# A change to a kernel

A Trainium2 kernel in raw Bass. Each change is traced through the code before it is run; then its result is given, and at the end why.

## The inputs

From the reference program:

~~~python
D_MODEL = 1024
BATCH = 1
SEQ = 512
DEPTH = 2
N_A_LAYERS = DEPTH // 2
N_B_LAYERS = DEPTH - N_A_LAYERS
EPS = 1e-6
CHUNK = 128
A_WIDTH = 2 * D_MODEL
A_GROUP_WIDTH = 256
A_GROUPS = A_WIDTH // A_GROUP_WIDTH
HEAD_DIM = 128
DILATED_GROUPS = ((128, 1), (512, 4), (2048, 16))
N_GROUPS = len(DILATED_GROUPS)
Q_HEADS_PER_GROUP = D_MODEL // HEAD_DIM
KV_HEADS_PER_GROUP = 2
Q_PER_KV = Q_HEADS_PER_GROUP // KV_HEADS_PER_GROUP
N_Q_HEADS = N_GROUPS * Q_HEADS_PER_GROUP
N_KV_HEADS = N_GROUPS * KV_HEADS_PER_GROUP
B_WIDTH = Q_HEADS_PER_GROUP * HEAD_DIM
BAND = 128
DEPTH_2 = 1
HEAD_DIM_2 = 64
FOX_HEADS = 8
DIFF_HEADS = 4
FOX_WIDTH = FOX_HEADS * HEAD_DIM_2
DIFF_WIDTH = DIFF_HEADS * 2 * HEAD_DIM_2
MIX_WIDTH = FOX_WIDTH + DIFF_WIDTH
IN_WIDTH = 3 * FOX_WIDTH + FOX_HEADS + 3 * DIFF_WIDTH
D_FF = ((8 * D_MODEL // 3 + 255) // 256) * 256
BLOCK_Q = 128
_drawn_inputs = setup_inputs
def setup_inputs(seed=0):
    out = dict(first_inputs(seed))
    for name, value in second_inputs(seed + 1).items():
        if name != "x":
            out[name + "_2"] = value
    return out
def setup_inputs(seed=0):
    import zlib
    import numpy as np
    out = dict(_drawn_inputs(seed))
    spreads = {}
    factors = {'a_ada_b': 8.0,
     'a_norm_g': 4.894,
     'a_sgu_g': 8.0,
     'a_b_spatial': 8.0,
     'kv_ada_b': 8.0,
     'kv_norm_g': 8.0,
     'k_norm_g': 8.0,
     'b_ada_b': 8.0,
     'b_norm_g': 8.0,
     'b_q_norm_g': 8.0,
     'ln1_g_2': 42.424,
     'ln2_g_2': 42.761,
     'b_f_2': 192.487,
     'fox_qk_g_2': 59.235,
     'diff_qk_g_2': 64.0,
     'diff_lam_2': 3.196,
     'diff_norm_g_2': 200.0}
    for name, (base, spread) in spreads.items():
        noise = np.random.default_rng([zlib.crc32(name.encode()), seed]).standard_normal(out[name].shape)
        drawn = base * np.exp(spread * noise) if base else spread * noise
        out[name] = __import__('jax').numpy.asarray(drawn.astype(out[name].dtype))
    for name, factor in factors.items():
        out[name] = (out[name] * factor).astype(out[name].dtype)
    return out
~~~

## The kernel

This version passes the check below. Parts that the changes do not touch are left out, as marked.

~~~python
import math
import numpy as np
import concourse.bass as bass
from concourse import mybir
from concourse.alu_op_type import AluOpType as ALU
F32 = mybir.dt.float32
F32R = mybir.dt.float32r
ACT = mybir.ActivationFunctionType
AX = mybir.AxisListType.X
P = 128
TOK = 512
TB = TOK // P
DM = 1024
KT = DM // P
EPS = 1e-6
AW = 2 * DM
AT = AW // P
GROUPS = 8
# ... lines 19 to 56 left out
def constants():
    i, j = np.arange(P)[:, None], np.arange(P)[None, :]
    ident = np.eye(P)
    ones = np.ones((P, P))
    half = np.kron(np.eye(2), np.ones((64, 64)))
# ... lines 62 to 71 left out
    slopes = np.broadcast_to(-np.array(SLOPES_B, np.float32), (P, 24))
    last = np.broadcast_to(np.array([EPS, 0.0, 0.0, 0.0]), (P, 4))
    tiles = [ident, ones, half, causal_t, np.where(d >= 0, d, FAR), np.where(i >= j, 0.0, -FAR), slopes, last]
    return [np.concatenate(part, axis=1).astype(np.float32) for part in (tiles, blocks)]
K_ID, K_ONE, K_HALF, K_TRI, K_DIST, K_MASK = 0, P, 2 * P, 3 * P, 4 * P, 4 * P + TOK
# ... lines 77 to 79 left out
def program(nc, d):
    base = 16512
    top = [base]
    def at(name, shape, off, dt=F32):
        return nc.alloc_sbuf_tensor_at(name, shape, dt, offset=off)
# ... lines 85 to 88 left out
    KB = 1024
# ... lines 90 to 108 left out
    v_sums = at("v_sums", [P, TB, GROUPS], take(128))
# ... lines 110 to 118 left out
    ident, ones, half_ones = consts[:, K_ID:K_ID + P], consts[:, K_ONE:K_ONE + P], consts[:, K_HALF:K_HALF + P]
# ... lines 120 to 132 left out
    big = top[0]
    v = at("v", [P, TB, AW], big)
    y_lo = at("y_lo", [P, TB, AW], big, F32R)
    y_hi = at("y_hi", [P, AT, TOK], big + 32 * KB, F32R)
    ada_up = [at(f"ada_up{s}", [P, 2, DM], big + 8 * KB * s) for s in range(UP)]
    ada_v = [at(f"ada_v{s}", [P, DM], big + 32 * KB + 4 * KB * s) for s in range(4)]
    x_n = at("x_n", [P, KT, TOK], big + 48 * KB)
    h_full = at("h_full", [P, KT, TOK], big + 48 * KB)
    csil = [at("csil0", [P, DM], big + 68 * KB), at("csil1", [P, DM], T[0])]
    ws_t = at("ws_t", [P, GROUPS, P], big + 64 * KB)
    ada_out = [at(f"ada_out{s}", [P, DM], off) for s, off in enumerate((off_ada, off_ada + 4 * KB, big + 64 * KB, big + 68 * KB))]
    b_sp = at("b_sp", [P, GROUPS, P], off_blocks)
    gelu_u = [at(f"gelu_u{s}", [P, TOK], T[2 + s]) for s in range(2)]
    tanh_z = at("tanh_z", [P, TOK], T[4])
    mixed = [at(f"mixed{s}", [P, TOK], T[5 + s]) for s in range(2)]
    v_stage = [at(f"v_stage{s}", [P, TB, P], T[7 + s]) for s in range(2)]
    v_sq = at("v_sq", [P, TB, 256], T[2])
    k_t = at("k_t", [P, NKV, TOK], big)
    v_b = at("v_b", [P, TB, NKV * P], big + 12 * KB)
    hk_hi = at("hk_hi", [P, KT, TOK], big + 24 * KB, F32R)
    hk_lo = at("hk_lo", [P, KT, TOK], big + 40 * KB, F32R)
    yb_hi = at("yb_hi", [P, QH, TOK], big + 24 * KB, F32R)
    yb_lo = at("yb_lo", [P, QH, TOK], big + 40 * KB, F32R)
    q_n = [[at(f"q_n{s}_{n}", [P, TOK], (big + 68 * KB, off_rstd, T[1])[n] if s == 0 else big + (56 + 2 * n) * KB) for n in range(3)]
           for s in range(2)]
    s_b = at("s_b", [P, 768], big + 62 * KB)
    p_t = at("p_t", [P, 768], big + 65 * KB)
    z_b = [at("z_b0", [P, TOK], T[2]), at("z_b1", [P, TOK], T[5])]
    z_t = at("z_t", [P, TOK], T[7])
    yb = at("yb", [P, TOK], T[8])
    blocks = at("blocks", [P, 9, P], off_blocks)
    qk = [[at(f"qk{s}_{n}", [P, TOK], big + (4 * s + n) * 2 * KB) for n in range(4)] for s in range(2)]
# ... lines 165 to 173 stand in the diff
    wf_lo = at("wf_lo", [P, KT, P], big + 60 * KB, F32R)
    gate_abs = at("gate_abs", [8, TOK], T[5])
    gate_exp = at("gate_exp", [8, TOK], T[5])
# ... lines 177 to 183 stand in the diff
    gu_hi = at("gu_hi", [P, FF1, TOK], big, F32R)
    gu_lo = at("gu_lo", [P, FF1, TOK], big + 32 * KB, F32R)
    tanh_g = [at(f"tanh_g{s}", [P, TOK], T[2 + s]) for s in range(2)]
    gu = [at(f"gu{s}", [P, TOK], T[4 + s]) for s in range(2)]
    G = [nc.alloc_psum_tensor(f"acc{n}", [P, TOK], F32) for n in range(4)]
    T0 = nc.alloc_psum_tensor("turn0", [P, TOK], F32)
    T1 = nc.alloc_psum_tensor("turn1", [P, TOK], F32)
    NB = nc.alloc_psum_tensor("norm", [P, TOK], F32)
    AD = nc.alloc_psum_tensor("ada", [P, TOK], F32)
    FIRST_V = ((G[0], T0, G[1], T1), (G[2], AD, G[3], NB))
    def sem(name):
        return nc.alloc_semaphore(name)
    vecs_loaded, consts_loaded, ws_loaded = sem("vecs_loaded"), sem("consts_loaded"), sem("ws_loaded")
    x_loaded = [sem("x_loaded0"), sem("x_loaded1")]
    small_loaded, blocks_loaded, stored = sem("small_loaded"), sem("blocks_loaded"), sem("stored")
    w_loaded = [sem("w_loaded0"), sem("w_loaded1")]
    c_loaded, c_spread_in, csil_ready = sem("c_loaded"), sem("c_spread_in"), sem("csil_ready")
    ada_loaded, ada_up_loaded = [sem("ada_loaded0"), sem("ada_loaded1")], [sem(f"ada_up_loaded{s}") for s in range(UP)]
    ada_v_loaded, ada_out_loaded = [sem(f"ada_v_loaded{s}") for s in range(4)], [sem(f"ada_out_loaded{s}") for s in range(4)]
    c2_loaded = sem("c2_loaded")
    w_first_loaded = [sem("w_first_loaded0"), sem("w_first_loaded1")]
    ada_done, mods_ready = sem("ada_done"), sem("mods_ready")
    up_done, up_out, gsa_done = sem("up_done"), sem("up_out"), sem("gsa_done")
    xn_done, one_ready = sem("xn_done"), sem("one_ready")
    hi_done, lo_done = sem("hi_done"), sem("lo_done")
    mm_done, acc_freed, v_gelu_done = sem("mm_done"), sem("acc_freed"), sem("v_gelu_done")
    gains_ready, ws_ready = sem("gains_ready"), sem("ws_ready")
    lam_part, lam_exp, lam_ready = sem("lam_part"), sem("lam_exp"), sem("lam_ready")
    sq_ready, sq_added, qsq_ready = sem("sq_ready"), sem("sq_added"), sem("qsq_ready")
    sum_done, ln_done, y0_done, half_done = sem("sum_done"), sem("ln_done"), sem("y0_done"), sem("half_done")
    newton_done, rstd_done = sem("newton_done"), sem("rstd_done")
    gs_done, hx_done, hhi_done, hlo_done = sem("gs_done"), sem("hx_done"), sem("hhi_done"), sem("hlo_done")
    hx_start = sem("hx_start")
    v_sums_done, v_stat_dve, v_stat_act = sem("v_sums_done"), sem("v_stat_dve"), sem("v_stat_act")
    v_staged, mix_done, mix_freed = sem("v_staged"), sem("mix_done"), sem("mix_freed")
    gelu_done, tanh_done, uz_done = sem("gelu_done"), sem("tanh_done"), sem("uz_done")
    y_done, yhi_done, ylo_done = sem("y_done"), sem("yhi_done"), sem("ylo_done")
    qk_done, s_freed, max_done, exp_done = sem("qk_done"), sem("s_freed"), sem("max_done"), sem("exp_done")
    inv_done, p_ready, turn_done = sem("inv_done"), sem("p_ready"), sem("turn_done")
    pt_act, pt_dve, pv_done = sem("pt_act"), sem("pt_dve"), sem("pv_done")
    z_exp, z_part = sem("z_exp"), sem("z_part")
# ... lines 225 to 231 stand in the diff
    tanhg_done, gz_done, guhi_done, gulo_done = sem("tanhg_done"), sem("gz_done"), sem("guhi_done"), sem("gulo_done")
    N_X0, N_X1, N_K, N_Q, N_X2, N_2 = 0, 1, 2, 8, 32, 33
    N_X3 = N_2 + 20
    def norm2(t, mi):
        return N_2 + 4 * t + max(0, t - 1) + mi
    def norm_d(a):
        return N_2 + (8, 13, 18, 19)[a]
    UNITS2 = [(kind, qb) for qb in range(TB) for kind in (2, 0, 1)]
    def ge(eng, semaphore, value):
        if not isinstance(value, int) or value > 0:
            eng.wait_ge(semaphore, value)
    def next_chunk(u, par):
        return (u, 1) if par == 0 else (u + 1, 0)
    def dilated(tile):
        return tile.rearrange("p (i r) -> p r i", r=4)
    def four(tile):
        return tile.rearrange("p (r i) -> p r i", r=4)
    def s_reads(u):
        before = sum(2 if kind == 2 else 1 for kind, qb in UNITS2[:u])
        return before, before % 2
    block = nc.Block()
    with block:
        @block.sync
        def _(sp):
            weights, ada_weights = d["weights"], d["ada"]
            def load(u, par, used=2048):
                src = weights[bass.ds(2 * u + par, 1), :, 0:used].rearrange("a p n -> p (a n)")
                sp.lower_ap_dma(src)
                ge(sp, lo_done, 2 * u + par - 3)
# ... lines 261 to 340 left out
        def _(pool):
# ... lines 342 to 345 left out
            def stage(j, par):
                ge(pool, mix_done, j - 1)
                nc.gpsimd.tensor_tensor(v_stage[par][:, :, :], v[:, :, bass.ds(j * P, P)],
                                        v_stat[:, 5, :].unsqueeze(2).broadcast_to([P, TB, P]), ALU.mult).then_inc(v_staged, 1)
# ... lines 350 to 379 left out
        def _(act):
            eps_col = consts[:, K_EPS:K_EPS + 1]
            def to_hi(u, par, used=2048):
# ... lines 383 to 385 left out
                nc.scalar.activation(w_hi[par][:, 0:used], w_raw[par][:, 0:used], ACT.Copy).then_inc(hi_done, 1)
            def rstd_start(k, total, count):
                act.wait_ge(sum_done, k + 1)
                ge(act, rstd_done, k)
# ... lines 390 to 406 left out
            act.dma_start(lam_rows[:, :], d["diff_lam_2"][0].rearrange("a b -> (a b)").partition_broadcast(P)).then_inc(small_loaded, 16)
            act.dma_start(bf_col[:, :], d["b_f_2"].rearrange("a h -> h a")).then_inc(small_loaded, 16)
            act.dma_start(wf_raw[:, :, :], d["forget"]).then_inc(small_loaded, 16)
            act.dma_start(csil[1][:, :], d["c_2"][0].partition_broadcast(P)).then_inc(c2_loaded, 16)
# ... lines 411 to 420 left out
            for kt in range(KT):
# ... lines 422 to 428 left out
                nc.scalar.activation(h_hi[:, kt, :], h_full[:, kt, :], ACT.Copy).then_inc(hhi_done, 1)
            act.dma_start(ws_t[:, :, :], d["spatial"]).then_inc(ws_loaded, 16)
            act.dma_start(b_sp[:, :, :], d["a_b_spatial"][0].rearrange("g t -> (g t)").partition_broadcast(P)
                          .rearrange("p (g t) -> p g t", g=GROUPS)).then_inc(small_loaded, 16)
            def v_chunk(u, par, first=False):
                n = 2 * u + par - W_V
                for hb in range(2):
                    act.wait_ge(mm_done, 4 * u + 2 * par + hb + 1)
                    if first:
# ... lines 438 to 445 left out
                    ge(act, v_sums_done, 2 * n + hb - 1)
# ... lines 447 to 469 left out
            def uz_pair(u):
                j = 2 * u - W_UZ
                for par in range(2):
                    to_hi(*next_chunk(u, par))
                    act.wait_ge(mm_done, 4 * u + 2 * par + 1)
                    ge(act, uz_done, j + par - 1)
                    nc.scalar.activation(gelu_u[par][:, :], G[2 * par][:, :], ACT.Gelu_apprx_tanh).then_inc(gelu_done, 1)
                    act.wait_ge(mm_done, 4 * u + 2 * par + 2)
                    ge(act, uz_done, j + par)
                    nc.scalar.activation(tanh_z[:, :], G[2 * par + 1][:, :], ACT.Tanh, scale=0.5).then_inc(tanh_done, 1)
                    act.wait_ge(y_done, j + par + 1)
                    nc.scalar.activation(y_hi[:, j + par, :], mixed[par][:, :], ACT.Copy).then_inc(yhi_done, 1)
# ... lines 482 to 506 left out
            def head(n, p, mho, attend, project):
# ... lines 508 to 519 left out
                def turn_copy(r):
                    act.wait_ge(turn_done, 4 * m + r + 1)
                    nc.scalar.activation(p_t[:, 0:TOK], T0[:, :], ACT.Copy).then_inc(pt_act, 1)
# ... lines 523 to 560 left out
            def out_round(n, p, mho):
                act.wait_ge(head_out, n - 1)
                nc.scalar.activation(yb_hi[:, mho + 4 * p, :], yb[:, :], ACT.Copy).then_inc(ybhi_done, 1)
# ... lines 564 to 572 left out
            for c in range(4):
                if c < 3:
                    to_hi(*divmod(W_OUTB + c + 2, 2))
                else:
                    act.wait_ge(wf_zeroed, 2)
                    act.wait_ge(small_loaded, 64)
                    nc.scalar.activation(wf_hi[:, :, 0:8], wf_raw[:, :, :], ACT.Copy).then_inc(wfhi_done, 1)
                for m in (2 * c, 2 * c + 1):
                    square_x(2, m, 2 * W_OUTB - 15 + m)
            rstd_start(N_X2, NB[:, :], DM)
            h_round(3, SHIFT_1, False, range(1))
            to_hi(*divmod(W_Q2 + 1, 2))
            h_round(3, SHIFT_1, False, range(1, KT))
            act.wait_ge(fg_done, 1)
            nc.scalar.activation(gate_abs[:, :], T0[0:8, :], ACT.Abs, bias=bf_col[:, :]).then_inc(fgate_act, 1)
            act.wait_ge(fgate_act, 1)
            nc.scalar.activation(gate_exp[:, :], gate_abs[:, :], ACT.Exp, scale=-1.0).then_inc(fgate_act, 1)
            act.preload_act_table_set("natural_log")
            act.wait_ge(fgate_act, 2)
            nc.scalar.activation(gate_ln[:, :], gate_exp[:, :], ACT.Ln, bias=ones[0:8, 0:1]).then_inc(fgate_act, 1)
            act.preload_act_table_set("natural_log_exp_and_others")
# ... lines 594 to 600 stand in the diff
            def diff_square(a):
                k = norm_d(a)
                act.wait_ge(pv2_done, 12 * a + 10)
                act.wait_ge(sum_done, k - 1)
                nc.scalar.activation(sq[k % 2][:, :], T1[:, :], ACT.Square).then_inc(qsq_ready, 1)
# ... lines 606 to 622 stand in the diff
                        kind, qb = UNITS2[u]
                        width = (qb + 1) * P
                        act.wait_ge(max2_done, n + 1)
                        for e in range(2 if kind == 2 else 1):
                            ex = nc.scalar.activation(s_2[n % 3][:, e, 0:width], s_2[n % 3][:, e, 0:width], ACT.Exp,
                                                      bias=stat2[:, 0, n % 2, e:e + 1], accum_out=stat2[:, 1, n % 2, e:e + 1])
                        ex.then_inc(exp2_done, 1)
                    if a >= 1 and u == 0:
                        diff_square(a - 1)
                    if a >= 1 and u == 2:
                        fox_round(a - 1)
                    if a >= 1 and u == 3:
                        diff_round(a - 1)
                    if t == 4 and u == 5:
                        to_hi(*divmod(W_OUT2 + 1, 2))
                    if project and u in (1, 4, 8) and (t, u) != (0, 1):
                        to_hi(*divmod(w0 + u // 4 + 1, 2))
                    if project and u in (1, 3, 5, 7):
                        k = norm2(t, u // 2)
                        act.wait_ge(mm_done, 2 * w0 + u // 2 + 1)
                        act.wait_ge(sum_done, k - 1)
                        nc.scalar.activation(sq[k % 2][:, :], G[u // 2 % 2][:, :], ACT.Square).then_inc(qsq_ready, 1)
                    if a >= 1 and u == 0:
# ... lines 646 to 654 stand in the diff
            rstd_start(norm_d(3), NB[:, :], P)
            fox_round(3)
            diff_round(3)
            for c in range(4):
                if c < 3:
                    to_hi(*divmod(W_OUT2 + c + 2, 2))
                for m in (2 * c, 2 * c + 1):
                    square_x(3, m, 2 * W_OUT2 - 15 + m)
            rstd_start(N_X3, NB[:, :], DM)
            h_round(4, SHIFT_2, False, range(1))
            to_hi(W_GU1 // 2, 1)
            h_round(4, SHIFT_2, False, range(1, KT))
            def gate_up(u, f, par, first):
                if not (isinstance(u, int) and par == 0):
                    to_hi(*next_chunk(u, par))
                act.wait_ge(mm_done, 4 * u + 2 * par + 1)
                ge(act, gulo_done, f + first - 1)
                nc.scalar.activation(tanh_g[par][:, :], G[2 * par][:, :], ACT.Tanh, scale=0.5).then_inc(tanhg_done, 1)
                act.wait_ge(acc_freed, 4 * u + 2 * par - 14)
                nc.scalar.activation(gu_hi[:, f, :], gu[par][:, :], ACT.Copy).then_inc(guhi_done, 1)
# ... lines 675 to 688 left out
        def _(dve):
# ... lines 690 to 693 left out
            def to_lo(u, par, used=2048):
                dve.wait_ge(hi_done, 2 * u + par - 1)
                ge(dve, lo_done, 2 * u + par - 2)
# ... lines 697 to 727 left out
            def h_scale(e, kt):
                ge(dve, hlo_done, 8 * e + kt - 1)
                stt(hx[kt % 2][:, :], x[:, kt, :], gscale[:, kt:kt + 1], x_rstd[:, :], ALU.mult, ALU.mult).then_inc(hx_done, 1)
            def x_norm(k, e, first):
# ... lines 732 to 737 left out
                dve.wait_ge(hx_start, first + 1)
# ... lines 739 to 754 left out
            def update_x(m, acc, gate, mm, n, dilate=False):
                dve.wait_ge(mm_done, mm)
                xm = dilated(x[:, m, :]) if dilate else x[:, m, :]
                stt(xm, four(acc) if dilate else acc, mods[:, bass.ds(m + gate, 1)], xm, ALU.mult, ALU.add).then_inc(acc_freed, n)
            def up_unit(kt):
# ... lines 760 to 764 left out
                pair = slice(2 * kt, 2 * kt + 2)
# ... lines 766 to 803 left out
            tri = consts[:, K_TRI:K_TRI + P].unsqueeze(1).broadcast_to([P, GROUPS, P])
# ... lines 805 to 812 left out
            dve.wait_ge(v_sums_done, 2 * GROUPS)
# ... lines 814 to 819 left out
            def uz_pair(u, cond):
                jj = 2 * u - W_UZ
                g = u - W_UZ // 2
                for par in range(2):
# ... lines 824 to 833 left out
                    stt(mix, (T0, T1)[par][:, :].rearrange("p (c t) -> p c t", c=TB), vecs[:, bass.ds(j + G_SGU, 1)],
                        b_sp[:, bass.ds(g, 1), :].broadcast_to([P, TB, P]), ALU.mult, ALU.add).then_inc(mix_freed, 1)
# ... lines 836 to 882 left out
            def head_output(n, p):
                dve.wait_ge(pv_done, 4 * (n - 1))
                nc.vector.tensor_tensor(yb[:, :], z_b[p][:, :], AD[:, :], ALU.mult).then_inc(head_out, 1)
# ... lines 886 to 888 left out
            def head(n, p, mh, mho, attend, project):
# ... lines 890 to 896 left out
                def z_divide(part, parts):
                    dve.wait_ge(z_part, 2 * n - 1)
                    s = slice(TOK // parts * part, TOK // parts * (part + 1))
# ... lines 900 to 903 left out
                def logits(r):
                    dve.wait_ge(qk_done, 4 * m + r + 1)
                    stt(s_b[:, 0:TOK], blocks[:, 3 - r:7 - r, :].rearrange("p b n -> p (b n)"), slope(0), G[2][:, :], ALU.mult, ALU.add)
                    for g in (1, 2):
                        last = stt(s_b[:, TOK + P * (g - 1):TOK + P * g], blocks[:, 6 + g, :], slope(g), G[3][:, P * (g - 1):P * g],
                                   ALU.mult, ALU.add)
                    last.then_inc(s_freed, 1)
# ... lines 911 to 917 left out
                def turn_copy(r):
                    dve.wait_ge(turn_done, 4 * m + r + 1)
                    nc.vector.tensor_copy(p_t[:, TOK:768], T1[:, 0:256]).then_inc(pt_dve, 1)
# ... lines 921 to 973 left out
            nc.vector.memset(gate_one[:, :], 1.0).then_inc(fgate_dve, 1)
            dve.wait_ge(fgate_act, 1)
            nc.vector.tensor_scalar(gate_min[:, :], T0[0:8, :], bf_col[:, :], 0.0, ALU.add, ALU.min).then_inc(fgate_dve, 1)
            dve.wait_ge(fgate_act, 3)
            dve.wait_ge(fgate_dve, 2)
            nc.vector.tensor_tensor(gate_log[:, :], gate_min[:, :], gate_ln[:, :], ALU.subtract).then_inc(fgate_dve, 1)
            dve.wait_ge(fgate_dve, 3)
            nc.vector.tensor_tensor_scan(cum[:, :], gate_one[:, :], gate_log[:, :], 0.0, ALU.mult, ALU.add).then_inc(fgate_dve, 1)
            def fox_rest(a):
                dve.wait_ge(mhi_done, 2 * a + 1)
                nc.vector.tensor_tensor(m_lo[:, a, :], AD[:, :], f32(m_hi[:, a, :]), ALU.subtract).then_inc(mlo_done, 1)
            def diff_norm(a):
                rstd_end(norm_d(a), NB[:, :], P)
                stt(d_out[:, :], T1[:, :], gains[:, 5:6], rstd[:, :], ALU.mult, ALU.mult).then_inc(d_done, 1)
            def diff_rest(a):
                dve.wait_ge(mhi_done, 2 * a + 2)
                nc.vector.tensor_tensor(m_lo[:, 4 + a, :], d_out[:, :], f32(m_hi[:, 4 + a, :]), ALU.subtract).then_inc(mlo_done, 1)
            def logits2(n):
                a, u = divmod(n, 12)
                kind, qb = UNITS2[u]
                width = (qb + 1) * P
# ... lines 995 to 1000 stand in the diff
                        biased = stt(s, consts[:, K_DIST + TOK - width:K_DIST + TOK], -SLOPES_D[a], score, ALU.mult, ALU.add)
                    else:
                        biased = stt(s, score, c_col[:, qb, 2 * a + kind:2 * a + kind + 1], c_row[2 * a + kind][:, 0:width],
                                     ALU.add, ALU.subtract)
                    biased.then_inc(s2_freed, 1)
                dve.wait_ge(s2_freed, 16 * a + before + sets)
                if kind < 2:
                    s = s_2[n % 3][:, 0, width - P:width]
                    nc.vector.tensor_tensor(s, s, consts[:, K_MASK:K_MASK + P], ALU.add).then_inc(bias2_done, 1)
                    dve.wait_ge(bias2_done, 8 * a + sum(1 for e in UNITS2[:u + 1] if e[0] < 2))
                nc.vector.tensor_reduce(stat2[:, 0, n % 2, 0:sets], s_2[n % 3][:, 0:sets, 0:width], AX, ALU.max, negate=True)\
                    .then_inc(max2_done, 1)
            def weights2(n):
                a, u = divmod(n, 12)
                kind, qb = UNITS2[u]
                width = (qb + 1) * P
                sets = 2 if kind == 2 else 1
                dve.wait_ge(exp2_done, n + 1)
                i0 = 20 * a + u + sum(2 for e in UNITS2[:u] if e[0] == 2)
                nc.vector.reciprocal(stat2[:, 2, n % 2, 0:sets], stat2[:, 1, n % 2, 0:sets]).then_inc(inv2_done, 1)
                dve.wait_ge(inv2_done, i0 + 1)
                p1 = s_2[n % 3][:, 0, 0:width]
                if kind < 2:
                    nc.vector.tensor_scalar(p1, p1, stat2[:, 2, n % 2, 0:1], None, ALU.mult).then_inc(p2_ready, 1)
                else:
# ... lines 1026 to 1028 left out
                    stt(p1, s_2[n % 3][:, 1, 0:width], lam_inv[:, 0:1], p1, ALU.mult, ALU.add).then_inc(p2_ready, 1)
            for t in range(5):
# ... lines 1031 to 1033 left out
                for u in range(13):
                    n = 12 * a + u
                    if attend and u < 12:
                        logits2(n)
                    if attend and n >= 1 and u < 12:
                        weights2(n - 1)
                    if t == 0 and u == 4:
                        dve.wait_ge(c_turned, 1)
                        nc.vector.tensor_copy(c_col[:, :, :], T1[:, 0:32].rearrange("p (t h) -> p t h", t=TB)).then_inc(c_col_ready, 1)
                    if a >= 1 and u == 1:
                        diff_norm(a - 1)
                    if a >= 1 and u == 3:
                        fox_rest(a - 1)
                    if a >= 1 and u == 4:
                        diff_rest(a - 1)
                    if project and u in (3, 5, 7, 9):
                        mi = u // 2 - 1
                        rstd_end(norm2(t, mi), NB[:, :], 64)
                        stt(qk[t % 2][mi][:, :], G[mi % 2][:, :], gains[:, 1 + mi:2 + mi], rstd[:, :], ALU.mult, ALU.mult).then_inc(acc_freed, 1)
                    if project and u in (10, 12):
                        half = u // 2 - 5
                        dve.wait_ge(mm_done, 2 * w0 + half + 5)
                        nc.vector.tensor_copy(v_2[t % 2][:, 2 * half:2 * half + 2, :], G[half][:, :].rearrange("p (t n) -> p t n", t=2))\
# ... lines 1057 to 1063 stand in the diff
            diff_rest(3)
            for c in range(4):
                w = W_OUT2 + c
                for half in range(2):
                    update_x(2 * c + half, G[2 * (w % 2) + half][:, :], GATE_1, 2 * w + half + 1, 1)
                if c < 3:
                    to_lo(*divmod(w + 2, 2))
            gain(4, SCALE_2, G_LN2, 2)
            x_norm(N_X3, 4, 2)
            h_split(4, SHIFT_2, False)
            def gate_up(u, f, par, first):
                if not (isinstance(u, int) and par == 0):
                    to_lo(*next_chunk(u, par))
                dve.wait_ge(tanhg_done, f + first + 1)
                stt(tanh_g[par][:, :], tanh_g[par][:, :], 1.0, G[2 * par][:, :], ALU.add, ALU.mult).then_inc(acc_freed, 1)
                dve.wait_ge(mm_done, 4 * u + 2 * par + 2)
                dve.wait_ge(acc_freed, 4 * u + 2 * par - 15)
                stt(gu[par][:, :], tanh_g[par][:, :], 0.5, G[2 * par + 1][:, :], ALU.mult, ALU.mult).then_inc(acc_freed, 1)
                dve.wait_ge(guhi_done, f + first + 1)
                nc.vector.tensor_tensor(gu_lo[:, f, :], gu[par][:, :], f32(gu_hi[:, f, :]), ALU.subtract).then_inc(gulo_done, 1)
# ... lines 1084 to 1102 left out
        def _(pe):
            def mm(out, lhsT, rhs, start, stop):
                return nc.tensor.matmul(out, lhsT, rhs, start=start, stop=stop)
            def split(out, parts, n, pieces):
                for kt in pieces:
                    a_hi, a_lo, b_hi, b_lo = parts(kt)
                    mm(out, a_hi, b_hi, kt == 0, False)
                    mm(out, a_hi, b_lo, False, False)
                    last = mm(out, a_lo, b_hi, False, kt == n - 1)
                return last
            def columns(out, par, half, kts, hi, lo_kt, pieces=None):
# ... lines 1114 to 1116 left out
                for kt in pieces or range(kts):
                    a_hi, a_lo = wh[:, kt, P * half:P * half + P], wl[:, kt, P * half:P * half + P]
                    mm(out, a_hi, hi[:, kt, :], kt == 0, False)
                    mm(out, a_hi, lo_kt(kt), False, False)
                    last = mm(out, a_lo, hi[:, kt, :], False, kt == kts - 1)
                return last
            def h_lo_of(kt):
                return h_lo[:, kt, :]
            def rows(out, par, t, lo, n, pieces=range(KT), h=(h_hi, h_lo)):
                wh = w_hi[par][:, :].rearrange("p (k n) -> p k n", k=KT)
                wl = w_lo[par][:, :].rearrange("p (k n) -> p k n", k=KT)
                s = slice(P * t, P * t + P)
# ... lines 1129 to 1133 left out
            def first_chunk(e, w, outs, hi, lo_kt, freed):
# ... lines 1135 to 1137 left out
                for kt in range(KT):
                    h_ready(e, kt)
                    for half in range(2):
                        last = columns(outs[half][:, :], w % 2, half, KT, hi, lo_kt, (kt,))
                        if kt == KT - 1:
                            last.then_inc(mm_done, 1)
            def add_squares(k, norm, sq=sq):
                pe.wait_ge(sq_added, 6 * k + 6)
                pe.wait_ge(newton_done, norm)
                mm(NB[:, :], ones, sq_sum[:, :], True, False)
                pe.wait_ge(sq_ready, 8 * k + 8)
                mm(NB[:, :], ones, sq[1][:, :], False, True).then_inc(sum_done, 1)
            pe.wait_ge(one_ready, 1)
            pe.wait_ge(c_loaded, 16)
            for n in range(2):
                mm(G[n][:, :], one_row[:, :], c_in[:, TOK * n:TOK * n + TOK], True, True).then_inc(c_spread_in, 1)
            pe.wait_ge(consts_loaded, 16)
            pe.wait_ge(sq_added, KT - 2)
            mm(NB[:, :], ones, sq_first[0][:, :], True, False)
            pe.wait_ge(sq_ready, KT)
            mm(NB[:, :], ones, sq_first[KT - 1][:, :], False, True).then_inc(sum_done, 1)
            def v_pair(u):
                n = 2 * u - W_V
                for par in range(2):
                    chunk_ready(u, par)
                    for hb in range(2):
                        ge(pe, v_gelu_done, 4 * u + 2 * par + hb - 3)
                        for t in range(2):
                            last = rows(G[2 * par + hb][:, 256 * t:256 * t + 256], par, 2 * hb + t, 0, 256)
                        last.then_inc(mm_done, 1)
            pe.wait_ge(csil_ready, 2)
            for kt in range(KT):
                pe.wait_ge(hx_done, kt + 1)
                for par in range(2):
                    if kt == 0:
                        pe.wait_ge(w_first_loaded[par], 16)
                    for t in range(TB):
                        last = mm(FIRST_V[par][t][:, 0:256], h_full[:, kt, P * t:P * t + P], w_first[par][:, kt, :], kt == 0, kt == KT - 1)
                        if kt == KT - 1 and t % 2 == 1:
                            last.then_inc(mm_done, 1)
# ... lines 1178 to 1180 left out
            def uz_pair(u):
                jj = 2 * u - W_UZ
                for par in range(2):
# ... lines 1184 to 1192 left out
                    ge(pe, mix_freed, j - 1)
                    for c in range(TB):
                        mixed_c = mm((T0, T1)[par][:, P * c:P * c + P], v_stage[par][:, c, :], ws_t[:, u - W_UZ // 2, :], True, True)
# ... lines 1196 to 1200 left out
            def out_a(u, first=False):
                for par in range(2):
# ... lines 1203 to 1205 left out
                    for piece in (range(KT), range(KT, AT - 2), range(AT - 2, AT)):
                        if first and par == 0:
                            pe.wait_ge(ylo_done, piece[-1] + 1)
                        last = columns(G[2 * par][:, :], par, 0, AT, y_hi, lambda kt: y_lo[:, :, P * kt:P * kt + P], piece)
                    last.then_inc(mm_done, 2)
# ... lines 1211 to 1216 left out
            def k_squares(c, half):
                pe.wait_ge(qsq_ready, 2 * c + half + 1)
                pe.wait_ge(newton_done, N_K + 2 * c + half)
                mm(NB[:, :], ones, sq[half][:, :], True, True).then_inc(sum_done, 1)
            for c in range(NKV // 2):
# ... lines 1222 to 1231 left out
                for half in range(2):
                    if c > 0:
                        pe.wait_ge(acc_freed, 2 * w + half - 17)
                    for t in range(2):
                        last = rows(G[2 + half][:, 256 * t:256 * t + 256], 1, 2 * half + t, 0, 256, h=(hk_hi, hk_lo))
                    last.then_inc(mm_done, 1)
# ... lines 1238 to 1241 left out
            def head(n, p, attend, project, prior):
# ... lines 1243 to 1251 left out
                def squares(mi):
                    pe.wait_ge(qsq_ready, k + mi - N_Q + NKV + 1)
                    pe.wait_ge(newton_done, k + mi)
                    mm(NB[:, :], ones, sq[0][:, :], True, True).then_inc(sum_done, 1)
                def scores(r):
# ... lines 1257 to 1260 left out
                    s = slice(P * r, P * r + P)
                    mm(G[2][:, :], q_n[q][0][:, s], k_t[:, q, :], True, True)
                    mm(G[3][:, 0:P], q_n[q][1][:, s], k_t[:, 2 + q, s], True, True)
                    mm(G[3][:, P:2 * P], q_n[q][2][:, s], k_t[:, 4 + q, s], True, True).then_inc(qk_done, 1)
                def turn(r):
                    pe.wait_ge(p_ready, 4 * m + r + 1)
                    for b in range(6):
                        bank = T0[:, P * b:P * b + P] if b < 4 else T1[:, P * (b - 4):P * (b - 3)]
                        turned = nc.tensor.transpose(bank, s_b[:, P * b:P * b + P], ident)
# ... lines 1270 to 1297 left out
            def values(m, q, r):
                pe.wait_ge(pt_act, 4 * m + r + 1)
                pe.wait_ge(pt_dve, 4 * m + r + 1)
                for b in range(6):
                    block_v, g = (b, 0) if b < 4 else (r, b - 3)
                    last = mm(AD[:, P * r:P * r + P], v_b[:, block_v, P * (2 * g + q):P * (2 * g + q + 1)], p_t[:, P * b:P * b + P],
                              b == 0, b == 5)
                last.then_inc(pv_done, 1)
# ... lines 1306 to 1321 left out
            def output(w0, hi, lo_kt, lo_made, rest, early):
                late = tuple(kt for kt in range(KT) if kt not in early)
                for c, kts in ((1, early), (0, rest), (1, late), (2, range(KT)), (3, range(KT))):
                    w = w0 + c
                    chunk_ready(*divmod(w, 2))
                    if c == 0:
                        pe.wait_ge(lo_made, KT)
                    for half in range(2):
                        if c >= 2:
                            pe.wait_ge(acc_freed, 2 * w + half - 19)
                        last = columns(G[2 * (w % 2) + half][:, :], w % 2, half, KT, hi, lo_kt, kts)
                        if kts is not early:
                            last.then_inc(mm_done, 1)
            pe.wait_ge(s_freed, 4 * QH)
            output(W_OUTB, yb_hi, yb_lo_of, yblo_done, (7,), (0, 4))
            add_squares(2, N_X2)
            pe.wait_ge(wflo_done, 1)
            chunk_ready(*divmod(W_Q2, 2))
            pe.wait_ge(acc_freed, 2 * W_Q2 - 17)
            for kt in range(KT):
                h_ready(3, kt)
                gates = split(T0[:, :], lambda kt: (wf_hi[:, kt, :], wf_lo[:, kt, :], h_hi[:, kt, :], h_lo[:, kt, :]), KT, (kt,))
                last = columns(G[0][:, :], W_Q2 % 2, 0, KT, h_hi, h_lo_of, (kt,))
            gates.then_inc(fg_done, 1)
            last.then_inc(mm_done, 1)
# ... lines 1347 to 1360 stand in the diff
                for b in range(UNITS2[n % 12][1] + 1):
                    turned = nc.tensor.transpose(T0[:, P * b:P * b + P], s_2[n % 3][:, 0, P * b:P * b + P], ident)
                turned.then_inc(turn2_done, 1)
# ... lines 1364 to 1390 stand in the diff
                w0 = W_Q2 + 3 * t
                a = t - 1
                attend, project = t >= 1, t < 4
                for u in range(12):
                    n = 12 * a + u
                    if attend:
# ... lines 1397 to 1404 stand in the diff
                            values2(n - 3)
                    if t == 0 and u == 4:
                        pe.wait_ge(fgate_dve, 4)
# ... lines 1408 to 1417 stand in the diff
                        mi, w = u // 2, w0 + u // 4
                        par = w % 2
                        if u % 4 == 0:
                            pe.wait_ge(lo_done, w - 1)
                        if u == 10 or (u % 2 == 0 and mi < 5):
                            pe.wait_ge(acc_freed, 2 * w0 + mi - 17)
                        if mi < 4:
                            last = columns(G[mi % 2][:, :], par, mi % 2, KT, h_hi, h_lo_of, range(4 * (u % 2), 4 * (u % 2) + 4))
                        else:
                            last = rows(G[mi % 2][:, 256 * (u % 2):256 * (u % 2) + 256], par, u - 8, 0, 256)
                        if u % 2 == 1:
                            last.then_inc(mm_done, 1)
                    if t == 0 and u in (2, 4, 6, 8):
                        head_squares(norm2(t, u // 2 - 1), half_ones)
                    if t == 4:
                        half = u % 2
                        if u < 2:
                            pe.wait_ge(lo_done, W_OUT2 - 1)
                            pe.wait_ge(acc_freed, 2 * W_OUT2 + half - 17)
                        pe.wait_ge(mlo_done, 4 if u < 8 else 6)
                        columns(G[half][:, :], W_OUT2 % 2, half, KT, m_hi, m_lo_of, ((0, 4, 1, 5, 2, 6)[u // 2],))
# ... lines 1439 to 1445 stand in the diff
            head_squares(norm_d(3), ones)
            values2(46)
            values2(47)
            pe.wait_ge(s2_freed, 64)
            output(W_OUT2, m_hi, m_lo_of, mlo_done, (3, 7), (0, 4, 1, 5))
            add_squares(3, N_X3)
            def gate_up(u, pars=range(2)):
                for par in pars:
                    chunk_ready(u, par)
                    for half in range(2):
                        pe.wait_ge(acc_freed, 4 * u + 2 * par + half - 19)
                        columns(G[2 * par + half][:, :], par, half, KT, h_hi, h_lo_of).then_inc(mm_done, 1)
            def gu_lo_of(kt):
                return gu_lo[:, kt, :]
            first_chunk(4, W_GU1, G, h_hi, h_lo_of, 2 * W_GU1 - 19)
            gate_up(W_GU1 // 2, (1,))
            with pe.Fori(W_GU1 // 2 + 1, W_DN1 // 2) as u:
                gate_up(u)
            def down(u, first=False):
                for par in range(2):
                    chunk_ready(u, par)
                    pe.wait_ge(acc_freed, 4 * u + 2 * par - 18)
                    for piece in (range(FF1 - 2), range(FF1 - 2, FF1)):
                        if first and par == 0:
                            pe.wait_ge(gulo_done, piece[-1] + 1)
                        last = columns(G[2 * par][:, :], par, 0, FF1, gu_hi, gu_lo_of, piece)
                    last.then_inc(mm_done, 2)
# ... lines 1473 to 1477 left out
            for w in range(W_DN2, W_END):
# ... lines 1479 to 1481 left out
                for piece in (range(FF2 - 2), range(FF2 - 2, FF2)) if w == W_DN2 else (range(FF2),):
                    if w == W_DN2:
                        pe.wait_ge(gulo_done, FF1 + piece[-1] + 1)
                    for half in range(2):
                        last = columns(G[2 * (w % 2) + half][:, :], w % 2, half, FF2, gu_hi, gu_lo_of, piece)
                        if piece[-1] == FF2 - 1:
                            last.then_inc(mm_done, 1)
INPUTS = ["c", "c_2", "a_b_spatial", "diff_lam_2", "b_f_2"]
def layout(inputs):
# ... lines 1491 to 1502 left out
    def gate_up(first, n):
        for f in range(first, first + n):
# ... lines 1505 to 1541 left out
    rows = [src[name].reshape(-1, P) for name in ("a_norm_g", "kv_norm_g", "b_norm_g", "ln1_g_2", "ln2_g_2", "a_sgu_g",
                                                  "k_norm_g", "b_q_norm_g", "diff_norm_g_2")]
    rows += [np.concatenate([src[name][0]] * 2, axis=1) for name in ("fox_qk_g_2", "diff_qk_g_2")]
    rows += [np.stack([mod_biases[name][P * j:P * j + P] for name, j in MOD_COLUMNS])]
    tiles, blocks = constants()
    arrays = {name: src[name] for name in INPUTS}
    arrays.update(weights=weights, ada=np.stack(ada[FIRST_MODS:]), ada_first=ada_first, vecs=np.concatenate(rows, axis=0).T, tiles=tiles, blocks=blocks,
# ... lines 1549 to 1551 left out
def kernel(**inputs):
# ... lines 1553 to 1556 left out
    d = {n[3:]: nc.dram_tensor(n, a.shape, mybir.dt.from_np(a.dtype), kind="ExternalInput").ap() for n, a in arrays.items()}
    d["out"] = nc.dram_tensor("out", (P, KT, TOK), F32, kind="ExternalOutput").ap()
# ... lines 1559 to 1561 left out
~~~

## The check

Each version is built for the chip and then run in the instruction-level simulator with its race detector on. The run must end, and the outputs must be finite and agree with the reference within bounds. A version can fail by a data race, a semaphore race, a deadlock, NaN or inf, wrong values, a read of memory that it has not written, or a refusal by the build. The simulator fills memory that was never written with NaN and refuses most reads of bytes that still belong to an earlier tile.

## Change 1, to the kernel above

~~~diff
--- before.py
+++ after.py
@@ -165,9 +165,11 @@
     v_2 = [at(f"v2{s}", [P, TB, 2 * P], big + (16 + 4 * s) * KB) for s in range(2)]
     m_hi = at("m_hi", [P, KT, TOK], big + 24 * KB, F32R)
     m_lo = at("m_lo", [P, KT, TOK], big + 40 * KB, F32R)
-    c_row = [at(f"c_row{n}", [P, TOK], big + (24 + 16 * (n % 2) + n // 2 * 2) * KB) for n in range(8)]
+    c_rows = [at(f"c_rows{kind}", [P, 4, TOK], big + (24 + 16 * kind) * KB) for kind in range(2)]
+    c_row = [c_rows[n % 2][:, n // 2, :] for n in range(8)]
+    cum_dram = nc.dram_tensor("cum_rows", (8, TOK), F32, kind="Internal").ap()
     s_2 = [at(f"s_2{s}", [P, 2, TOK], off) for s, off in enumerate((big + 56 * KB, big + 60 * KB, off_blocks))]
-    pt_2 = [at(f"pt_2{s}", [P, TOK], big + 64 * KB + 2 * KB * s) for s in range(2)]
+    pt_2 = [at(f"pt_2{s}", [P, TOK], big + 64 * KB + 2 * KB * s) for s in range(3)]
     lam_rows = at("lam_rows", [P, 256], T[8])
     lam_prod = at("lam_prod", [P, 128], T[8] + KB)
     wf_hi = at("wf_hi", [P, KT, P], big + 56 * KB, F32R)
@@ -177,7 +179,7 @@
     gate_ln = at("gate_ln", [8, TOK], T[5])
     gate_min = at("gate_min", [8, TOK], T[7])
     gate_log = at("gate_log", [8, TOK], T[7])
-    gate_one = at("gate_one", [8, TOK], big + 68 * KB)
+    gate_one = at("gate_one", [8, TOK], big + 70 * KB)
     cum = at("cum", [8, TOK], T[8])
     d_out = at("d_out", [P, TOK], T[7])
     assert big + 72 * KB <= 229344, big
@@ -225,7 +227,7 @@
     head_out, ybhi_done, yblo_done = sem("head_out"), sem("ybhi_done"), sem("yblo_done")
     wf_zeroed, wfhi_done, wflo_done, fg_done = sem("wf_zeroed"), sem("wfhi_done"), sem("wflo_done"), sem("fg_done")
     fgate_act, fgate_dve, c_turned, c_col_ready = sem("fgate_act"), sem("fgate_dve"), sem("c_turned"), sem("c_col_ready")
-    c_spread, c_row_ready = sem("c_spread"), sem("c_row_ready")
+    cum_stored, c_row_loaded = sem("cum_stored"), sem("c_row_loaded")
     qk2_done, s2_freed, bias2_done, max2_done, exp2_done = sem("qk2_done"), sem("s2_freed"), sem("bias2_done"), sem("max2_done"), sem("exp2_done")
     inv2_done, p2_ready, turn2_done, pt2_done, pv2_done = sem("inv2_done"), sem("p2_ready"), sem("turn2_done"), sem("pt2_done"), sem("pv2_done")
     d_done, mhi_done, mlo_done = sem("d_done"), sem("mhi_done"), sem("mlo_done")
@@ -594,7 +596,7 @@
             def turn2_copy(n):
                 act.wait_ge(turn2_done, n + 1)
                 width = (UNITS2[n % 12][1] + 1) * P
-                nc.scalar.activation(pt_2[n % 2][:, 0:width], T0[:, 0:width], ACT.Copy).then_inc(pt2_done, 1)
+                nc.scalar.activation(pt_2[n % 3][:, 0:width], T0[:, 0:width], ACT.Copy).then_inc(pt2_done, 1)
             def fox_round(a):
                 act.wait_ge(pv2_done, 12 * a + 12)
                 nc.scalar.activation(m_hi[:, a, :], AD[:, :], ACT.Copy).then_inc(mhi_done, 1)
@@ -606,17 +608,22 @@
             def diff_round(a):
                 act.wait_ge(d_done, a + 1)
                 nc.scalar.activation(m_hi[:, 4 + a, :], d_out[:, :], ACT.Copy).then_inc(mhi_done, 1)
-            def spread_copy(n):
-                act.wait_ge(c_spread, n + 1)
-                nc.scalar.activation(c_row[n][:, :], (T0, T1)[n % 2][:, :], ACT.Copy).then_inc(c_row_ready, 1)
+            def spread_load():
+                act.wait_ge(cum_stored, 16)
+                for kind in range(2):
+                    rows = cum_dram.rearrange("(a k) t -> k a t", k=2)[kind]
+                    act.dma_start(c_rows[kind][:, :, :], rows.partition_broadcast(P)).then_inc(c_row_loaded, 16)
             for t in range(5):
                 w0 = W_Q2 + 3 * t
                 a = t - 1
                 attend, project = t >= 1, t < 4
                 for u in range(12):
                     n = 12 * a + u
-                    if t == 0 and u >= 6:
-                        spread_copy(u - 6)
+                    if t == 0 and u == 4:
+                        act.wait_ge(fgate_dve, 4)
+                        act.dma_start(cum_dram, cum[:, :]).then_inc(cum_stored, 16)
+                    if t == 0 and u == 6:
+                        spread_load()
                     if attend and n >= 2:
                         turn2_copy(n - 2)
                     if attend:
@@ -646,9 +653,6 @@
                         rstd_start(norm_d(a - 1), NB[:, :], P)
                     if project and u in (2, 4, 6, 8):
                         rstd_start(norm2(t, u // 2 - 1), NB[:, :], 64)
-                if t == 0:
-                    spread_copy(6)
-                    spread_copy(7)
             turn2_copy(46)
             diff_square(3)
             turn2_copy(47)
@@ -995,6 +999,8 @@
                 before, first = s_reads(u)
                 sets = 2 if kind == 2 else 1
                 dve.wait_ge(qk2_done, n + 1)
+                if kind == 1 and n > 2:
+                    dve.wait_ge(turn2_done, n - 2)
                 for e in range(sets):
                     s, score = s_2[n % 3][:, e, 0:width], G[2 + (first + e) % 2][:, 0:width]
                     if kind == 2:
@@ -1057,7 +1063,7 @@
                             .then_inc(acc_freed, 1)
                 if t == 0:
                     dve.wait_ge(c_col_ready, 1)
-                    dve.wait_ge(c_row_ready, GROUPS)
+                    dve.wait_ge(c_row_loaded, 32)
             weights2(47)
             diff_norm(3)
             fox_rest(3)
@@ -1347,14 +1353,17 @@
             def scores2(n):
                 a, u = divmod(n, 12)
                 kind, qb = UNITS2[u]
+                if kind == 1:
+                    return
                 before, first = s_reads(u)
-                for e in range(2 if kind == 2 else 1):
+                for e in range(2):
                     if 16 * a + before + e >= 2:
                         pe.wait_ge(s2_freed, 16 * a + before + e - 1)
-                    half = slice(64 * e, 64 * e + 64) if kind == 2 else slice(64 * kind, 64 * kind + 64)
-                    qt, kt_ = (qk[a % 2][2], qk[a % 2][3]) if kind == 2 else (qk[a % 2][0], qk[a % 2][1])
-                    score = mm(G[2 + (first + e) % 2][:, 0:(qb + 1) * P], qt[half, P * qb:P * qb + P], kt_[half, 0:(qb + 1) * P], True, True)
-                score.then_inc(qk2_done, 1)
+                    half = slice(64 * e, 64 * e + 64)
+                    score = mm(G[2 + e][:, 0:(qb + 1) * P], qk[a % 2][kind][half, P * qb:P * qb + P], qk[a % 2][kind + 1][half, 0:(qb + 1) * P],
+                               True, True)
+                    if kind == 0 or e == 1:
+                        score.then_inc(qk2_done, 1)
             def turn2(n):
                 pe.wait_ge(p2_ready, n + 1)
                 ge(pe, pt2_done, n)
@@ -1364,27 +1373,28 @@
             def values2(n):
                 a, u = divmod(n, 12)
                 kind, qb = UNITS2[u]
+                if kind == 0:
+                    return
                 pe.wait_ge(pt2_done, n + 1)
-                if u == 1:
+                if u == 2:
                     ge(pe, mlo_done, 2 * a - 1)
                 if u == 0:
                     pe.wait_ge(acc_freed, 2 * (W_Q2 + 3 * a) - 10)
                     ge(pe, d_done, a)
+                q = slice(P * qb, P * qb + P)
                 for b in range(qb + 1):
-                    pt = pt_2[n % 2][:, P * b:P * b + P]
+                    s = slice(P * b, P * b + P)
                     if kind == 2:
-                        out, vt = T1[:, P * qb:P * qb + P], v_2[a % 2][:, b, P:2 * P]
+                        last = mm(T1[:, q], v_2[a % 2][:, b, P:2 * P], pt_2[n % 3][:, s], b == 0, b == qb)
                     else:
-                        out, vt = AD[64 * kind:64 * kind + 64, P * qb:P * qb + P], v_2[a % 2][:, b, 64 * kind:64 * kind + 64]
-                    last = mm(out, vt, pt, b == 0, b == qb)
-                last.then_inc(pv2_done, 1)
+                        for e in range(2):
+                            half = slice(64 * e, 64 * e + 64)
+                            last = mm(AD[half, q], v_2[a % 2][:, b, half], pt_2[(n - 1 + e) % 3][:, s], b == 0, b == qb)
+                last.then_inc(pv2_done, 1 if kind == 2 else 2)
             def head_squares(k, lhs):
                 pe.wait_ge(qsq_ready, k - N_2 + 31)
                 pe.wait_ge(newton_done, k)
                 mm(NB[:, :], lhs, sq[k % 2][:, :], True, True).then_inc(sum_done, 1)
-            def spread(n):
-                ge(pe, c_row_ready, n - 1)
-                mm((T0, T1)[n % 2][:, :], ident[0:8, n:n + 1].broadcast_to([8, P]), cum[:, :], True, True).then_inc(c_spread, 1)
             def m_lo_of(kt):
                 return m_lo[:, kt, :]
             for t in range(5):
@@ -1397,8 +1407,6 @@
                         if u == 0:
                             pe.wait_ge(acc_freed, 2 * w0 - 18)
                         scores2(n)
-                        if n == 2:
-                            pe.wait_ge(c_row_ready, GROUPS)
                         if n >= 2:
                             turn2(n - 2)
                         if n >= 3:
@@ -1408,10 +1416,6 @@
                         for b in range(TB):
                             turned = nc.tensor.transpose(T1[:, 8 * b:8 * b + 8], cum[:, P * b:P * b + P], ident[0:8, 0:8])
                         turned.then_inc(c_turned, 1)
-                    if t == 0 and u >= 5:
-                        if u == 5:
-                            pe.wait_ge(c_col_ready, 1)
-                        spread(u - 5)
                     if t > 0 and project and u in (2, 4, 6, 8):
                         head_squares(norm2(t, u // 2 - 1), half_ones)
                     if project and (t > 0 or u >= 2):
@@ -1439,7 +1443,7 @@
                     if a >= 1 and u == 0:
                         head_squares(norm_d(a - 1), ones)
                 if t == 0:
-                    spread(7)
+                    pe.wait_ge(c_col_ready, 1)
             turn2(46)
             values2(45)
             turn2(47)
~~~

### Trace

1. Hunks in order.
 - SBUF: `c_row` becomes slices of `c_rows[kind]` [P,4,TOK] at big+24K and big+40K. A DRAM tensor `cum_rows` (8,TOK) is added. `pt_2` gets a third slot at big+68K. `gate_one` moves from big+68K to big+70K.
 - Semaphores: `cum_stored` and `c_row_loaded` replace `c_spread` and `c_row_ready`.
 - ACT: `turn2_copy` uses `n % 3`. `spread_copy` gives way to a store of `cum` at t=0 u=4 and two broadcast loads at u=6.
 - DVE: `logits2` gains a `turn2_done` wait for kind 1, and waits `c_row_loaded` 32 after t=0.
 - PE: `scores2` does kinds 0 and 1 together and `values2` does the pair at kind 1. The `mlo_done` wait moves to u==2, `spread` goes, and `c_col_ready` is awaited at the end of t=0.

2. Space and addresses. `c_rows0` holds 4·512·4 = 8 KB at 24–32K, and slice n//2 sits at 2 KB·(n//2). That is the old formula `24 + 16 * (n % 2) + n // 2 * 2`, so each `c_row[n]` keeps its bytes. `pt_2[2]` covers 68–70K and `gate_one` 70–72K, which ends exactly at the asserted `big + 72 * KB`. In 68–72K the printed tensors are `csil0`, `ada_out3` and `q_n[0][0]`, all from earlier phases. `pt_2[2]` no longer shares bytes with `gate_one`.

3. Does the DMA into `c_rows` hit live `yb_hi`/`yb_lo` (24–56K)? The chain is: ACT waits `cum_stored` 16, whose store was issued after `act.wait_ge(fgate_dve, 4)`. The scan behind it needs `fgate_act` 3, and the Abs needs `fg_done`. `fg_done` sits on the last `gates` matmul, issued after `output(W_OUTB, ...)`. The Trainium skill states that matmuls complete in program order, so every read of yb is over. Closed by `act.wait_ge(fg_done, 1)`.

4. Is the DRAM round trip ordered and correct? The store reads `cum` after `fgate_dve` reaches 4, its scan increment. The load waits for the full 16, and the DMA page of the Trainium skill asks for exactly that completion wait. `rearrange("(a k) t -> k a t", k=2)[kind]` gives rows kind, kind+2, kind+4, kind+6, so slice a is row 2a+kind. `logits2` reads `c_row[2*a+kind]` = `c_rows[kind][:, a, :]`, which matches. The broadcast has shape [P,4,512], equal to the destination. Two loads add 16 each and DVE waits for all 32, so no partial count is relied on.

5. Can ACT hang at u=4? The wait needs DVE's scan, which stands before DVE's loop and needs only `fgate_act` 3, already issued by ACT before its loop. No cycle. `cum` at T[8]: DVE passes `c_row_loaded` 32 only after the store has landed. The later T[8] users are partly in unprinted lines; the old code read `cum` up to `spread(7)`, later than the store.

6. PSUM T0/T1 with `spread` gone. T0 held the gates, read by ACT's Abs and DVE's `gate_min`; PE waits `fgate_dve` 4 at t=0 u=4, past both. T1 held the turned `cum`; PE waits `c_col_ready` 1 before t=1. The removed n==2 wait guarded spread copies that no longer exist.

7. `scores2` by hand. `s_reads`: kind 2 has before=4qb, kind 0 has 4qb+2, kind 1 has 4qb+3 with first=1. Hence kind 1's `G[2 + (first + e) % 2]` is G[3], which is where kind 0's e=1 writes. The operands are `qk[..][0]` and `[1]` for kind 0 and `[2]`, `[3]` for kind 2; the halves 0–63 and 64–127 are the two fox heads.
 `qk2_done`: n=0 gives 1; n=1 gives 2, then 3; n=3 gives 4. `logits2(n)` waits n+1, so each increment is the right one.
 `s2_freed`: n=1 waits 1 and 2, both from `logits2(0)`. n=3 waits 3 and 4, from `logits2(1)` and `logits2(2)`. n=46 (a=3, before=14) waits 61 and 62, both from `logits2(45)`. The total is 64, as the tail waits.

8. Early kind-1 scores: is `s_2[n%3]` overwritten while `turn2(n-3)` still reads it? The scores for n=5 are issued in trip 4, before `turn2(2)`, so `qk2_done` no longer covers it. The new `dve.wait_ge(turn2_done, n - 2)` waits 3 at n=5, which is the increment of `turn2(2)`. For n=2 no predecessor exists. At n=47 it waits 45, `turn2(44)`, issued in trip 46. Kinds 0 and 2 are issued after the previous trip's `turn2(n-3)`, so `qk2_done` suffices for them.
 Deadlock? `turn2(2)` in trip 4 needs `p2_ready` 3 from `weights2(2)` in DVE trip 3, and `pt2_done` 2 from ACT trip 3. DVE reaches the wait only in trip 5. No loop.

9. `pt_2` reuse. `values2(n)` with kind 1 runs in PE trip n+3 and reads slots (n-1)%3 and n%3. Slot (n-1)%3 is rewritten by `turn2_copy(n+2)`, which waits `turn2_done` n+3; `turn2(n+2)` is issued in trip n+4, after `values2(n)`. Example n=2: slot 1 is rewritten by copy 4, whose turn stands in trip 6, while `values2(2)` stands in trip 5. For kind 2, n=3: slot 0 is rewritten by copy 6, turn in trip 8, values in trip 6. At the tail, `values2(46)` returns (kind 0) and `values2(47)` waits `pt2_done` 48, then reads slots 1 and 2. All safe through in-order PE completion.

10. AD accumulation is now interleaved: e=0 on partitions 0–63, e=1 on 64–127, same columns, each starting at b==0. Does one start clear the other's bits? The PSUM page of the Trainium skill makes the cleared region bank × quadrants written, and these are quadrants 0–1 against 2–3, stated as independent. Both matmuls contract over all 128 rows, so the row-tile hazard does not arise. Earlier columns, though cleared of bits, are complete and keep their data.

11. `pv2_done` counts: 3 per qb, 12 per a. `diff_square` waits 12a+10: three qb give 9, then u=9 gives 10, the last T1 write. `fox_round` waits 12a+12, reached only at u=11. AD reuse: the first AD write of block a is now u=2, guarded by `mlo_done` 2a-1, the increment of `fox_rest(a-1)`. That is issued in DVE trip 3, before PE's trip 5, and needs `fox_round(a-1)` from ACT trip 2, whose `pv2_done` comes from PE trip 2. No cycle.

12. `fox_round(a)` overwrites `c_row[2a]` through `m_hi[:, a]`, and `fox_rest(a)` overwrites `c_row[2a+1]`. Both follow all of block a's values, hence its logits.

13. No fault was found. The riskiest new access is DVE's write of `s_2[n % 3]` for kind 1, closed by `dve.wait_ge(turn2_done, n - 2)`; the next is the `c_rows` load, closed by `cum_stored` and `c_row_loaded` 32. What remains open is builder acceptance of the Internal DRAM tensor and the two-dimensional broadcast, against which no printed line speaks. The forecast is a pass.

Verdict before the run: it passes the check (chance of passing: 87 in 100).

### Result

The version passed the check. It also gave the right result on a Trainium2 chip.

## Why change 1 passed

A near version failed with a data race:

~~~text
RaceCondition: Single-core race (core 0)
WRITE(s_22_164) without proper synchronization with prior op READ(s_22_164) which is PE instruction #4051, but this WRITE is only synchronized with PE instructions through #4050.
Prior Instruction I-8101 :  PE Matmult wait:S[pt2_done]>=2 out=[dt.float32@turn0_set:[[512, 128], [1, 128]]] in=[dt.float32@consts_62_set:[[1180, 128], [1, 128]], dt.float32@s_22_164_set:[[1024, 128], [1, 128]]] start_tensor_calc=True stop_tensor_calc=True is_transpose=True tile_size=(128, 128) tile_position=(0, 0)  update:S[turn2_done]++1
[cut]
~~~

From that version to this one:

~~~diff
--- before.py
+++ after.py
@@ -1000,4 +1000,6 @@
                 sets = 2 if kind == 2 else 1
                 dve.wait_ge(qk2_done, n + 1)
+                if kind == 1 and n > 2:
+                    dve.wait_ge(turn2_done, n - 2)
                 for e in range(sets):
                     s, score = s_2[n % 3][:, e, 0:width], G[2 + (first + e) % 2][:, 0:width]
~~~

The place most easily broken is the reuse of an `s_2` slot. In the kernel before the change, `scores2(5)` ran in trip 5, after `turn2(2)` in trip 4. The DVE's `dve.wait_ge(qk2_done, n + 1)` therefore also covered the transposes that read slot 2. The change makes the kind-1 score in the kind-0 trip: `scores2(4)` issues both matmuls, and `turn2(2)` follows them. `qk2_done` 6 for n=5 can then arrive while the transpose still reads `s_2[2]`. The added `dve.wait_ge(turn2_done, n - 2)` waits for 3, the increment of `turn2(2)`.

The near version lacks only that wait. Its message names a transpose of `s_22_164` waiting for `pt2_done` >= 2, which fits `turn2(2)` with one block. The write is "only synchronized with PE instructions through #4050", one short of the transpose, #4051. The writer is not named; it is likely `logits2(5)`, and #4050 is likely the second score matmul of `scores2(4)`.

The rule is that a wait orders a write only behind what its increment covers. The message shows this. The PSUM and TensorE pages add that matmuls complete in program order, so a semaphore on an earlier matmul says nothing of a later one.

The trace in hindsight. The forecast was right, and step 8 decided it: it found the score moved ahead of `turn2(2)` and closed it with the added wait, whose numbers recount (3 at n=5, 45 at n=47).

Step 5 is slightly false: "needs only `fgate_act` 3". The scan also stands behind `dve.wait_ge(fgate_dve, 3)`, which earlier DVE instructions meet, so there is still no cycle.

The counts in steps 7, 9 and 11 recount, 61 and 62 at n=46 included. Step 5 left later users of T[8] to unprinted lines. The pass settles step 13's doubt about the builder accepting the Internal DRAM tensor and the broadcast load.

To carry over. When a change issues a producer matmul earlier, check whether its semaphore was also the only cover for an older PE read of the buffer that the consumer overwrites. If that read now comes later in program order, that semaphore no longer covers it, and a wait that does cover the read is needed, such as one on the read's own increment or on one of a later matmul or transpose; here it is the wait on `turn2_done`.
